# A change to a kernel

A Trainium2 kernel in raw Bass. Each change is traced through the code before it is run; then its result is given, and at the end why.

## The inputs

From the reference program:

~~~python
D_MODEL = 1024
BATCH = 1
SEQ = 256
DEPTH = 2
N_MIXERS = 2
HEAD_DIM = 64
N_Q_HEADS = D_MODEL // HEAD_DIM
N_KV_HEADS = N_Q_HEADS // 4
GQA_GROUP = N_Q_HEADS // N_KV_HEADS
WINDOW = 128
BLOCK = 128
ROT_DIM = HEAD_DIM // 4
ROPE_THETA = 500000.0
LRU_WIDTH = D_MODEL
LRU_BLOCKS = 4
LRU_BLOCK_W = LRU_WIDTH // LRU_BLOCKS
CONV_WIDTH = 4
CONV_LEFT = 2
LRU_C = 8.0
N_EXPERTS = 16
EXPERT_FF = D_MODEL
CAPACITY_FACTOR = 2
LN_EPS = 1e-5
ALPHA = (2 * DEPTH) ** 0.25
BETA = (8 * DEPTH) ** -0.25
N_ATTN_LAYERS = (DEPTH + 1) // 2
N_LRU_LAYERS = DEPTH // 2
GRID_W = 64
CTX_LEN = 256
DEEPNORM_ALPHA = (2 * DEPTH) ** 0.25
DEEPNORM_BETA = (8 * DEPTH) ** -0.25
LN_EPS_2 = 1e-6
N_EVEN = (DEPTH + 1) // 2
N_ODD = DEPTH // 2
GLA_HEADS = 4
GLA_DK = 64
GLA_DV = 128
GLA_QK_W = GLA_HEADS * GLA_DK
GLA_V_W = GLA_HEADS * GLA_DV
GLA_GATE_RANK = 16
GLA_TAU = 16.0
GLA_CHUNK = 64
MLA_HEADS = 8
MLA_NOPE = 64
MLA_ROPE = 32
MLA_V = 64
MLA_Q_RANK = 256
MLA_KV_RANK = 128
Q_BLOCK = 128
def setup_inputs(seed=0):
    out = dict(first_inputs(seed))
    for name, value in second_inputs(seed + 1).items():
        if name != "x":
            out[name + "_2"] = value
    return out
def setup_inputs(seed=0):
    import zlib
    import numpy as np
    out = dict(_drawn_inputs(seed))
    spreads = {}
    factors = {'attn_sink': 8.0,
     'lru_b_rgate': 8.0,
     'lru_b_igate': 8.0,
     'ctx_2': 3.227,
     'ada_b_2': 4.372,
     'gla_b_2': 7.516,
     'gla_norm_g_2': 8.0,
     'mla_q_norm_g_2': 8.0,
     'mla_w_uq_2': 3.756,
     'mla_kv_norm_g_2': 8.0,
     'sgu_b_2': 4.807}
    for name, (base, spread) in spreads.items():
        noise = np.random.default_rng([zlib.crc32(name.encode()), seed]).standard_normal(out[name].shape)
        drawn = base * np.exp(spread * noise) if base else spread * noise
        out[name] = __import__('jax').numpy.asarray(drawn.astype(out[name].dtype))
    for name, factor in factors.items():
        out[name] = (out[name] * factor).astype(out[name].dtype)
    return out
~~~

## The kernel

This version passes the check below. Parts that the changes do not touch are left out, as marked.

~~~python
from contextlib import ExitStack
import numpy as np
import concourse.bass as bass
from concourse import mybir
F32 = mybir.dt.float32
U32 = mybir.dt.uint32
F32R = mybir.dt.float32r
ACT = mybir.ActivationFunctionType
ALU = mybir.AluOpType
AX = mybir.AxisListType
P = 128
D = 1024
S = 256
H = S // P
# ... lines 15 to 20 left out
SLOTS = 7
# ... lines 22 to 31 left out
PACK = P // CAP
# ... lines 33 to 37 left out
GH, GK, GV, GR, GCH = 4, 64, 128, 16, 64
GTAU = 16.0
NCH = S // GCH
# ... lines 41 to 85 left out
    same = (s_ // GCH) == (t_ // GCH)
# ... lines 87 to 89 left out
    row, col = (token // 64).astype(np.float32), (token % 64).astype(np.float32)
# ... lines 91 to 105 left out
    def tell(self, name, *events, by=1):
        self.count[name] = self.count.get(name, 0) + by
        for event in events:
            self.value[event] = (self.sem(name), self.count[name])
        return self.sem(name), by
    def after(self, *event):
        if self.counting:
            return self.value.get(event, (None, 0))
        return self.value[event]
# ... lines 115 to 117 left out
    def then_inc(self, sem, by):
        return self
# ... lines 120 to 124 left out
        self.engine, self.counting, self.passed = engine, counting, {}
# ... lines 126 to 129 left out
    def wait_ge(self, sem, value):
        if self.counting or value <= self.passed.get(id(sem), 0):
            return
        self.passed[id(sem)] = value
        self.engine.wait_ge(sem, value)
# ... lines 135 to 147 left out
        self.copy, self.activation = pick(engine.copy), pick(engine.activation)
# ... lines 149 to 151 left out
class Memory:
    def __init__(self, nc):
        self.nc, self.base, self.at = nc, -(-nc.sbuf_base // 32) * 32, 0
        self.size = (nc.sbuf_top - self.base) // 4
    def place(self, name, at, dims, dt=F32):
        n = int(np.prod(dims))
        assert at + n <= self.size, (name, at + n, self.size)
        handle = self.nc.alloc_sbuf_tensor_at(name, [P, *dims], dt, offset=self.base + 4 * at)
        return handle[tuple(slice(None) for _ in range(len(dims) + 1))]
# ... lines 161 to 169 left out
def units():
    order, occupant, state = [], {}, {"slots": list(range(SLOTS)), "at": 0}
# ... lines 172 to 182 left out
    def expert_units(layer):
        step = 0
# ... lines 185 to 197 left out
        at = state["at"] % SLOTS
# ... lines 199 to 217 left out
    for i, (name, _) in enumerate(EVEN_W):
# ... lines 219 to 227 left out
    for name, _ in ODD_W:
# ... lines 229 to 233 left out
class Program:
    def __init__(self, nc, sig, buf, dram, out, rows_dram, counting):
        self.nc, self.sig, self.B, self.d, self.out, self.rows_dram = nc, sig, buf, dram, out, rows_dram
        sig.counting, sig.count = counting, {}
# ... lines 238 to 257 left out
        at = {n: slot for n, slot, _ in self.B.units}
# ... lines 259 to 263 left out
        sig, a = self.sig, self.a
        raw, hi = self.plain(name), self.B.slot_r[self.B.place_of[f"{name}_hi"]]
        before = self.B.before_of[f"{name}_hi"]
# ... lines 267 to 273 left out
        sig, v = self.sig, self.v
# ... lines 275 to 287 left out
        for _ in range(n):
            self.pe.matmul(bank[:, 0:P], self.B.ident, self.B.ident, start=True, stop=True)
    def turn_x_tensor(self, stage, banks):
        sig, pe, x = self.sig, self.pe, self.B.x
        for half in range(H):
# ... lines 293 to 300 left out
        sig, a = self.sig, self.a
# ... lines 302 to 306 left out
        sig, v = self.sig, self.v
# ... lines 308 to 313 left out
    def out_part_tensor(self, stage, banks, y, y_event, names, free, half, tiles):
        sig, pe = self.sig, self.pe
        w = [self.plain(name).rearrange("p (t c) -> p t c", t=T) for name in names]
        rows = slice(half * P, (half + 1) * P)
# ... lines 318 to 329 left out
        sig, pe = self.sig, self.pe
# ... lines 331 to 339 left out
        sig, a, d = self.sig, self.a, self.d
        _, gain, bias, i = next(s for s in STAGES if s[0] == stage)
# ... lines 342 to 345 left out
        sig, v, B = self.sig, self.v, self.B
# ... lines 347 to 350 left out
        sig, v, B = self.sig, self.v, self.B
        x = B.x[:, half, :]
        one = slice(half, half + 1)
# ... lines 354 to 364 left out
        sig, g, B = self.sig, self.g, self.B
        one = slice(half, half + 1)
# ... lines 367 to 370 left out
        sig, v, x = self.sig, self.v, self.B.x
        for half in range(H):
# ... lines 373 to 380 left out
        sig, sp, d, B = self.sig, self.sp, self.d, self.B
        sp.dma_start(B.ident, d["k_ident"]).then_inc(*sig.tell("ident_loaded", ("ident",), by=16))
        x_rows = d["x"].rearrange("o (h p) d -> p (o h) d", p=P)
        for half in range(H):
            sp.dma_start(B.x[:, half, :], x_rows[:, half, :]).then_inc(*sig.tell(f"x{half}_loaded", ("x", "input", half), by=16))
        for name, slot, before in B.units:
# ... lines 387 to 401 left out
        for half in range(H):
# ... lines 403 to 406 left out
        sig, sp, d, B = self.sig, self.sp, self.d, self.B
# ... lines 408 to 410 left out
    def unit_parts(self, name, slot):
        d = self.d
        tiles = lambda w, c0, c: w.rearrange("(p t) n -> p t n", t=T)[:, :, c0:c0 + c]
# ... lines 414 to 422 left out
        if name.startswith("gu"):
            layer, e, k = (int(i) for i in name[2:].split("_"))
            rows = d["moe_w_gate_up"][layer][e].rearrange("(p t) n -> p t n", t=T)
            return [(slot.rearrange("p (t n) -> p t n", t=2), rows[:, 2 * k:2 * k + 2, :])]
        if name.startswith("down"):
            layer, e, k = (int(i) for i in name[4:].split("_"))
            rows = d["moe_w_down"][layer][e].rearrange("(j c s) n -> c j (s n)", j=PACK, s=2)
# ... lines 430 to 449 left out
    def feature_pair(self, stage, name, w, cols, h, bank, width=P):
        sig, pe = self.sig, self.pe
# ... lines 452 to 458 left out
    def token_half(self, stage, name, w, c, n, h, half, bank):
        sig, pe = self.sig, self.pe
        rows = slice(half * P, (half + 1) * P)
# ... lines 462 to 472 left out
    def attention_tensor(self):
        sig, pe, B, K = self.sig, self.pe, self.B, self.B.bank
# ... lines 475 to 478 left out
        for t in range(T):
            pe.wait_ge(*sig.after("weights", "qkv2", t // 2))
            pe.wait_ge(*sig.after("features", "attention", t // 2))
            for half in range(H):
                rows = slice(half * P, (half + 1) * P)
# ... lines 484 to 506 left out
        for half in range(H):
# ... lines 508 to 512 left out
        vals = B.qkv[:, :, 768 + 512:]
# ... lines 514 to 573 left out
        sig, v, B = self.sig, self.v, self.B
# ... lines 575 to 589 left out
        sig, v, B, K = self.sig, self.v, self.B, self.B.bank
# ... lines 591 to 595 left out
        v.tensor_copy(*self.take_qkv(2, 1)).then_inc(*sig.tell("vector_moved", ("qkv_taken", 2, 1)))
# ... lines 597 to 603 left out
        v.tensor_copy(*self.take_qkv(0, 1)).then_inc(*sig.tell("vector_moved", ("qkv_taken", 0, 1)))
        for c, half in ((2, 0), (2, 1), (0, 0), (0, 1)):
# ... lines 606 to 608 left out
        v.tensor_copy(B.columns, K[6][:, 0:96]).then_inc(*sig.tell("vector_moved", ("columns",)))
        v.wait_ge(*sig.after("qT_turned", 0))
        v.tensor_copy(B.qT[:, 0:2, :].rearrange("p a b -> p (a b)"), K[self.QT_BANKS[0]]).then_inc(*sig.tell("vector_moved", ("qT", 0)))
        v.wait_ge(*sig.after("qkv", 1, 1))
        v.tensor_copy(*self.take_qkv(1, 1)).then_inc(*sig.tell("vector_moved", ("qkv_taken", 1, 1)))
# ... lines 614 to 641 left out
                v.tensor_copy(B.qT[:, 4:6, :].rearrange("p a b -> p (a b)"), K[self.QT_BANKS[2]]).then_inc(*sig.tell("vector_moved", ("qT", 2)))
# ... lines 643 to 645 left out
                v.tensor_copy(B.o[:, i // 2, :], K[self.O_BANKS[i // 2 % 2]][:, 0:S]).then_inc(*sig.tell("vector_moved", ("o", i // 2)))
        self.residual_vector("attention", [K[i] for i in self.OUT_BANKS])
    def attention_scalar(self):
        sig, a, B, K, d = self.sig, self.a, self.B, self.B.bank, self.d
# ... lines 650 to 690 left out
        sig, g, B, d = self.sig, self.g, self.B, self.d
# ... lines 692 to 694 left out
        for dd in range(2):
            g.dma_start(B.w2[dd * GR:(dd + 1) * GR, dd * 256:(dd + 1) * 256], d["gla_w2_2"][0, dd]).then_inc(
                *sig.tell("gate_weights_loaded", ("w2",), by=16))
        for name, key, at in COLUMNS:
# ... lines 699 to 704 left out
        for half in range(H):
            self.norm_pool("attention", half)
    def modulation_tensor(self, layer, c):
        sig, pe, B = self.sig, self.pe, self.B
        w = self.plain(f"ada{layer}{c}").rearrange("p (t c) -> p t c", t=T)
        bank = B.bank[6 + c // 4][:, c % 4 * P:c % 4 * P + P]
# ... lines 711 to 717 left out
        sig, v, B = self.sig, self.v, self.B
# ... lines 719 to 727 left out
        sig, g, B = self.sig, self.g, self.B
# ... lines 729 to 733 left out
    def modulation_store_pool(self, layer):
        sig, g, B = self.sig, self.g, self.B
        g.wait_ge(*sig.after("ada_rows", layer))
        rows = self.rows_dram[layer].rearrange("r (c j n) -> r j c n", j=PACK, n=P)
# ... lines 738 to 745 left out
        sig, v, B = self.sig, self.v, self.B
# ... lines 747 to 758 left out
        sig, pe, B = self.sig, self.pe, self.B
        for _ in range(14):
# ... lines 761 to 788 left out
        for half in range(H):
            tokens(f"v0{half}", "ctx_kv", wk, 256, 256, half)
        yield
        for half in range(H):
# ... lines 793 to 800 left out
        for half in range(H):
# ... lines 802 to 812 left out
        for dd in range(2):
# ... lines 814 to 832 left out
        sig, v, B = self.sig, self.v, self.B
        for _ in range(6):
# ... lines 835 to 839 left out
        for _ in range(6):
            yield
        v.wait_ge(*sig.after("ctx_loaded"))
        for half in range(H):
# ... lines 844 to 852 left out
        for half in range(H):
# ... lines 854 to 887 left out
        for dd in range(2):
# ... lines 889 to 920 left out
        sig, a, B = self.sig, self.a, self.B
        for _ in range(14 + 4):
# ... lines 923 to 945 left out
        for dd in range(2):
# ... lines 947 to 962 left out
        sig, g, B, d = self.sig, self.g, self.B, self.d
        self.modulation_store_pool(0)
        for _ in range(7):
# ... lines 966 to 969 left out
        for _ in range(7):
# ... lines 971 to 973 left out
        for _ in range(4 + 5):
# ... lines 975 to 979 left out
        sig, a = self.sig, self.a
# ... lines 981 to 985 left out
        sig, v = self.sig, self.v
# ... lines 987 to 989 left out
        sig, g = self.sig, self.g
# ... lines 991 to 993 left out
        sig, v = self.sig, self.v
        self.rms_vector(f"{who}_latent", ss, KVR)
        v.wait_ge(*sig.after("root_mean", f"{who}_latent"))
        for half in range(H):
# ... lines 998 to 1000 left out
        sig, pe, B = self.sig, self.pe, self.B
        pe.wait_ge(*sig.after("latents_scaled", who))
        for half in range(H):
# ... lines 1004 to 1012 left out
        pe, B = self.pe, self.B
# ... lines 1014 to 1023 left out
        sig, a = self.sig, self.a
# ... lines 1025 to 1032 left out
        sig, v = self.sig, self.v
# ... lines 1034 to 1038 left out
        sig, pe, B, K = self.sig, self.pe, self.B, self.B.bank
# ... lines 1040 to 1045 left out
        for half in range(H):
            pe.wait_ge(*sig.after("x", BEFORE[stage], half))
        for half in range(H):
# ... lines 1049 to 1055 left out
        for half in range(H):
# ... lines 1057 to 1063 left out
        for half in range(H):
# ... lines 1065 to 1068 left out
        for half in range(H):
# ... lines 1070 to 1085 left out
        for half in range(H):
# ... lines 1087 to 1158 left out
        sig, v, B, K = self.sig, self.v, self.B, self.B.bank
# ... lines 1160 to 1175 left out
        for half in range(H):
# ... lines 1177 to 1183 left out
        for _ in range(CAP // 8):
# ... lines 1185 to 1198 left out
        for half in range(H):
# ... lines 1200 to 1203 left out
        for half in range(H):
# ... lines 1205 to 1210 left out
            v.tensor_copy(B.xs[:, t, :], K[(2, 3, 4, 0, 1)[t % 5]]).then_inc(*sig.tell("vector_moved", ("gathered", stage, t)))
        v.wait_ge(*sig.after("back_turned", stage, 1))
        v.tensor_copy(B.back[:, 2:4, :].rearrange("p a b -> p (a b)"), K[1]).then_inc(*sig.tell("vector_moved", ("back", stage, 1)))
        for half in range(H):
# ... lines 1215 to 1368 left out
    def recurrent_vector(self):
# ... lines 1370 to 1386 left out
        for pair in range(0, T, 2):
            for j in range(CW):
                for f in (pair, pair + 1):
                    tap = B.padded[:, f, j:j + S]
                    if j == 0:
                        v.wait_ge(*sig.after("lru_input", f // 2))
                        v.tensor_scalar(B.xc[:, f, :], tap, self.column("conv_w", f), self.column("conv_b", f), ALU.mult,
                                        ALU.add).then_inc(*sig.tell("convolved", ("conv", f)))
                    else:
                        v.wait_ge(*sig.after("conv", f))
                        v.scalar_tensor_tensor(B.xc[:, f, :], tap, self.column("conv_w", 8 * j + f), B.xc[:, f, :], ALU.mult,
                                               ALU.add).then_inc(*sig.tell("convolved", ("conv", f)))
        def decays(z):
            for f in range(0, T, 2):
# ... lines 1401 to 1405 left out
                v.scalar_tensor_tensor(B.R[z][:, f:f + 2, :], B.two[k], 1.0, B.R[z][:, f:f + 2, :], ALU.add, ALU.mult).then_inc(
                    *sig.tell("grown", ("grown", z)))
        def scans(z):
# ... lines 1409 to 1416 left out
            for f in range(T):
                v.wait_ge(*sig.after("scan_in", z, f))
                v.tensor_tensor_scan(B.R[z][:, f, back], B.a_buf[z][:, f, back], B.I[z][:, f, back], 0.0, ALU.mult, ALU.add).then_inc(
                    *sig.tell("scan_steps", ("scanned", z, f), ("free", "decay_room")))
                if z == 1:
                    v.wait_ge(*sig.after("scanned", 1, f))
                    v.tensor_tensor(B.R[0][:, f, :], B.R[0][:, f, :], B.R[1][:, f, :], ALU.add).then_inc(*sig.tell("lru_outputs"))
# ... lines 1424 to 1434 left out
    def recurrent_scalar(self):
# ... lines 1436 to 1440 left out
        def inputs(unit, first, job):
            for i in (0, 2):
                a.wait_ge(*sig.after("lru", unit, i))
                f, bank = first + i, self.lru_bank(job + i // 2)
                if unit in ("lru2", "lru3"):
                    a.copy(B.padded[:, f:f + 2, 2:S + 2], bank.rearrange("p (a b) -> p a b", a=2)).then_inc(
# ... lines 1447 to 1513 left out
    def modulated_vector(self, stage, banks, slot, hi, lo):
# ... lines 1515 to 1521 left out
        for half in range(H):
            v.wait_ge(*sig.after("flat_mean", stage, half))
            v.tensor_scalar(B.flat_var[:, half:half + 1], B.flat_mv[:, half, 1:2], EPS_SECOND, None, ALU.add).then_inc(
# ... lines 1525 to 1529 left out
        v.wait_ge(*sig.after("modulation", 0 if stage == "even" else 1))
        for pair in (0, 2):
            v.wait_ge(*sig.after("flat_turned", stage, pair))
            for t in (2 * pair, 2 * pair + 1):
                v.tensor_scalar(lo[:, t, :], banks[pair][:, (t % 2) * S:(t % 2 + 1) * S], B.mod[:, slot, 1, t:t + 1],
                                B.mod[:, slot, 0, t:t + 1], ALU.mult, ALU.add).then_inc(*sig.tell("modulated", ("modulated", stage, pair)))
# ... lines 1536 to 1540 left out
    def modulated_scalar(self, stage, banks, slot, hi, lo):
        sig, a, B = self.sig, self.a, self.B
        a.wait_ge(*sig.after("modulation", 0 if stage == "even" else 1))
# ... lines 1544 to 1548 left out
        for pair in range(T // 2):
            both = slice(2 * pair, 2 * pair + 2)
            a.wait_ge(*sig.after("modulated", stage, pair))
            a.copy(hi[:, both, :], lo[:, both, :]).then_inc(*sig.tell("h_rounded", ("h_rounded", stage, pair)))
# ... lines 1553 to 1559 left out
    def gated_residual_vector(self, stage, banks, gate, tmp):
        sig, v, x = self.sig, self.v, self.B.x
        v.wait_ge(*sig.after("gate_row", stage))
        for half in range(H):
            for c in range(2):
# ... lines 1565 to 1570 left out
                v.scalar_tensor_tensor(xs, xs, ALPHA, tmp[c], ALU.mult, ALU.add).then_inc(*sig.tell("summed", ("summed", stage, half, c)))
# ... lines 1572 to 1604 left out
    def even_free(self, job):
# ... lines 1606 to 1608 left out
        elif i >= 2:
            pe.wait_ge(*sig.after("modulated", "even", i - 2))
# ... lines 1611 to 1621 left out
    def even_tensor(self):
# ... lines 1623 to 1628 left out
        def run(job):
# ... lines 1630 to 1633 left out
            if job in ("cq", "ckr", "v"):
                c, n = {"cq": (32, QR), "ckr": (32 + QR, CKR), "v": (0, 512)}[job]
                for half in range(H):
                    self.even_free(f"{job}{half}")
                    last = self.token_half("even", name, w, c, n, h, half, self.even_bank(f"{job}{half}"))
                    last.then_inc(*sig.tell("projected", ("even", f"{job}{half}"), *free))
# ... lines 1640 to 1646 left out
            last.then_inc(*sig.tell("projected", ("even", job), *free))
# ... lines 1648 to 1650 left out
    def even_out(self):
        B = self.B
        return ("even", [B.bank[i] for i in self.EVEN_OUT], B.yT, lambda j: ("gla_y", j) if j < GH else ("mla_y", j - GH),
                ("even_out0", "even_out1"), (("o_gla", 0), ("o_gla", 1), ("gla_y", 1), ("gla_y", 3)))
    def even_take(self, job):
# ... lines 1656 to 1661 left out
        if job in ("v0", "v1"):
            return B.vals[:, int(job[1]), :], bank
        dst = {"q": B.qT_gla, "k": B.kT_gla, "gg0": B.ggT[:, 0:2, :], "gg2": B.ggT[:, 2:4, :], "mg0": B.mgT[:, 0:2, :],
               "mg2": B.mgT[:, 2:4, :]}[job]
        return dst.rearrange("p a b -> p (a b)"), bank
    def even_vector(self):
        sig, v, B, K = self.sig, self.v, self.B, self.B.bank
        self.modulated_vector("even", K, 0, B.h_hi["even"], B.h_raw["even"])
# ... lines 1670 to 1672 left out
        def run(job):
            for j in {"cq": ("cq1",), "ckr": ("ckr1",), "q": ("q",), "v": ("v1",)}.get(job, ()):
                v.wait_ge(*sig.after("even", j))
                if j == "q":
                    v.tensor_scalar(*self.even_take(j), GK ** -0.5, None, ALU.mult).then_inc(*sig.tell("vector_moved", ("even_taken", j)))
                else:
                    v.tensor_copy(*self.even_take(j)).then_inc(*sig.tell("vector_moved", ("even_taken", j)))
        self.even_order("vector", run, self.split_weights_vector, self.linear_vector(), self.latent_vector())
        self.gated_residual_vector("even", [K[i] for i in self.EVEN_OUT], B.even_gate, B.even_tmp)
    def even_scalar(self):
        sig, a, B, K = self.sig, self.a, self.B, self.B.bank
        self.norm_rows_scalar("even")
        for dst, key in ((B.reset, "k_reset"), (B.tri, "k_tri")):
            a.dma_start(dst, self.d[key]).then_inc(*sig.tell("chunk_tables_loaded", ("chunk_tables",), by=16))
        self.modulated_scalar("even", K, 0, B.h_hi["even"], B.h_raw["even"])
# ... lines 1688 to 1690 left out
        def run(job):
            for j in {"lr": ("lr",), "cq": ("cq0",), "ckr": ("ckr0",), "k": ("k",), "v": ("v0",)}.get(job, (job,)):
                if job == "q":
                    continue
                a.wait_ge(*sig.after("even", j))
                if j[0:2] in ("gg", "mg"):
                    a.activation(*self.even_take(j), ACT.Silu).then_inc(*sig.tell("scalar_moved", ("even_taken", j)))
                else:
                    a.copy(*self.even_take(j)).then_inc(*sig.tell("scalar_moved", ("even_taken", j)))
        self.even_order("scalar", run, self.split_weights_scalar, self.linear_scalar(), self.latent_scalar())
    def even_pool(self):
        self.modulated_pool("even")
# ... lines 1703 to 1708 stand in the diff
            self.beside_free(f"gate{i}")
            pe.wait_ge(*sig.after("even_taken", "lr"))
            self.log_gates_tensor(self.beside_bank(f"gate{i}"), i, B.lrT).then_inc(*sig.tell("side_products", ("beside", f"gate{i}")))
        yield
        pe.wait_ge(*sig.after("even_taken", "v1"))
        for job in ("gg0", "gg2", "mg0"):
            pe.wait_ge(*sig.after("even_taken", job))
        for dd in range(2):
            banks = [K[(0, 1, 3, 0)[2 * dd + k]] for k in range(2)]
            pe.wait_ge(*sig.after("decayed", dd))
            if dd:
                pe.wait_ge(*sig.after("att", 0, 0))
            for i in range(2):
                for half in range(H):
                    hs = slice(half * P, (half + 1) * P)
                    for k in range(2):
                        r = slice(64 * k, 64 * k + 64)
                        last = pe.matmul(banks[k][:, (2 * i + half) * P:(2 * i + half + 1) * P], B.ke[dd][r, i, hs], B.qe[dd][r, i, hs],
                                         start=True, stop=True)
                        if i == 1 and half == H - 1:
                            last.then_inc(*sig.tell("mixed", ("att_product", dd, k)))
            yield
            bank = K[(2, 1)[dd]]
            if dd:
                pe.wait_ge(*sig.after("att", 0, 1))
            for half in range(H):
                for i in range(2):
                    o = half * S + i * P
                    last = pe.transpose(bank[:, o:o + P], B.kend[dd][:, i, half * P:(half + 1) * P], B.ident)
            last.then_inc(*sig.tell("mixed", ("kend_turned", dd)))
            yield
        out = (K[2], K[3])
        pe.wait_ge(*sig.after("kendT", 0))
        pe.wait_ge(*sig.after("att", 1, 0))
        pe.wait_ge(*sig.after("even_taken", "v0"))
        pe.wait_ge(*sig.after("even_taken", "v1"))
        started = [False, False]
        for half in range(H):
            for dd in range(2):
                for h in range(GH):
                    pe.wait_ge(*sig.after("att", dd, h % 2))
# ... lines 1750 to 1782 stand in the diff
        pe.wait_ge(*sig.after("o_normed"))
        for half in range(H):
            for pair in range(2):
                for h in (2 * pair, 2 * pair + 1):
                    o = (h % 2) * S + half * P
                    last = pe.transpose(K[pair][:, o:o + P], B.o_gla[:, half, h * GV:(h + 1) * GV], B.ident)
                if half == 1:
                    last.then_inc(*sig.tell("mixed", ("gla_turned", pair)))
# ... lines 1791 to 1796 left out
    def linear_vector(self):
        sig, v, B, K = self.sig, self.v, self.B, self.B.bank
        for i in (0, 2):
            v.wait_ge(*sig.after("beside", f"gate{i}"))
            self.log_gates_bias_vector(self.beside_bank(f"gate{i}"), i, B.z_gla).then_inc(
                *sig.tell("vector_moved", ("beside_taken", f"gate{i}"), ("gates_biased", "even", i)))
        yield
        v.wait_ge(*sig.after("log_terms", "even"))
        v.scalar_tensor_tensor(B.z_gla, B.z_gla, 0.0, B.t_gla, ALU.min, ALU.subtract).then_inc(*sig.tell("log_gates", ("log_gates", "even")))
        yield
        v.wait_ge(*sig.after("chunk_tables"))
        v.wait_ge(*sig.after("log_gates", "even"))
        for dd in range(2):
            for i in range(2):
                back = slice(None) if dd == 0 else slice(None, None, -1)
                v.tensor_tensor_scan(B.bT[:, 2 * dd + i, :][:, back], B.reset[:, dd, :][:, back], B.z_gla[:, 2 * dd + i, :][:, back], 0.0,
                                     ALU.mult, ALU.add).then_inc(*sig.tell("cumulated", ("cumulated",)))
        yield
        v.wait_ge(*sig.after("cumulated"))
        for dd in range(2):
            chunks = lambda ap: ap.rearrange("p i (c t) -> p (i c) t", c=NCH)
            b = chunks(B.bT[:, 2 * dd:2 * dd + 2, :])
            mid = b[:, :, (GCH // 2 - 1 if dd == 0 else GCH // 2)].unsqueeze(2).to_broadcast([P, 2 * NCH, GCH])
            end = b[:, :, (GCH - 1 if dd == 0 else 0)].unsqueeze(2).to_broadcast([P, 2 * NCH, GCH])
            v.tensor_tensor(chunks(B.qe[dd]), b, mid, ALU.subtract).then_inc(*sig.tell("exponents", ("exponents", dd)))
            v.tensor_tensor(chunks(B.kend[dd]), b, end, ALU.subtract).then_inc(*sig.tell("exponents", ("exponents", dd)))
        yield
        for dd in range(2):
            v.wait_ge(*sig.after("decay_exp", dd))
            v.wait_ge(*sig.after("even_taken", "q"))
            v.wait_ge(*sig.after("even_taken", "k"))
            for buf, src in ((B.kend[dd], B.kT_gla), (B.ke[dd], B.kT_gla), (B.qe[dd], B.qT_gla), (B.qb[dd], B.qT_gla)):
                v.tensor_tensor(buf, buf, src, ALU.mult).then_inc(*sig.tell("decayed", ("decayed", dd)))
        yield
# ... lines 1831 to 1837 stand in the diff
                v.wait_ge(*sig.after("att_product", dd, k))
                for i in range(2):
                    for half in range(H):
                        c = (2 * i + half) * P
                        v.copy_predicated(B.att[dd][:, 2 * i + k, half * P:(half + 1) * P], B.tri[:, dd, :], bank[:, c:c + P]).then_inc(
                            *sig.tell("att_masked", ("att", dd, k)))
# ... lines 1844 to 1874 stand in the diff
        by_head = lambda ap: ap.rearrange("p a (h n) -> p (a h) n", h=GH)
        v.wait_ge(*sig.after("gla_squares"))
        v.tensor_reduce(B.gla_ss, by_head(B.gla_junk), AX.X, ALU.add).then_inc(*sig.tell("squares_summed", ("squares", "gla")))
        self.rms_vector("gla", B.gla_ss, GV)
        yield
        v.wait_ge(*sig.after("root_mean", "gla"))
        v.wait_ge(*sig.after("o_gla", 0))
        v.wait_ge(*sig.after("o_gla", 1))
        v.tensor_tensor(by_head(B.o_gla), by_head(B.o_gla), B.gla_r.unsqueeze(2).to_broadcast([P, H * GH, GV]), ALU.mult).then_inc(
# ... lines 1884 to 1892 left out
    def linear_scalar(self):
        sig, a, B, K = self.sig, self.a, self.B, self.B.bank
        for i in (0, 2):
            a.wait_ge(*sig.after("gates_biased", "even", i))
# ... lines 1897 to 1900 left out
        a.activation(B.t_gla, B.t_gla, ACT.Ln, bias=1.0).then_inc(*sig.tell("log_terms", ("log_terms", "even")))
        yield
        yield
        for dd in range(2):
            last = B.bT[:, 2 * dd:2 * dd + 2, :].rearrange("p i (c t) -> p (i c) t", c=NCH)[:, :, (GCH - 1 if dd == 0 else 0)]
# ... lines 1906 to 1908 left out
            a.activation(B.qe[dd], B.qe[dd], ACT.Exp, scale=1.0 / GTAU).then_inc(*sig.tell("decay_exp"))
            a.activation(B.kend[dd], B.kend[dd], ACT.Exp, scale=-1.0 / GTAU).then_inc(*sig.tell("decay_exp"))
            a.activation(B.qb[dd], B.bT[:, 2 * dd:2 * dd + 2, :], ACT.Exp, scale=1.0 / GTAU).then_inc(*sig.tell("decay_exp"))
            a.activation(B.end[:, dd, :], last, ACT.Exp, scale=1.0 / GTAU).then_inc(*sig.tell("decay_exp", ("decay_exp", dd)))
            yield
        for dd in range(2):
            yield
# ... lines 1916 to 1922 stand in the diff
        for half in range(H):
            a.wait_ge(*sig.after("o_gla", half))
            a.activation(B.gla_junk[:, half, :], B.o_gla[:, half, :], ACT.Square).then_inc(*sig.tell("gla_squares", ("gla_squares",)))
        for _ in range(4):
            yield
        a.wait_ge(*sig.after("gla_turned", 1))
        a.wait_ge(*sig.after("ada_stored", 0))
# ... lines 1930 to 1941 stand in the diff
        sig, pe, B, K = self.sig, self.pe, self.B, self.B.bank
        yield
        self.beside_free("lat")
        self.turned_latents_tensor(self.beside_bank("lat"), B.ckr, "even").then_inc(*sig.tell("side_products", ("beside", "lat")))
        yield
        self.beside_free("cqT")
# ... lines 1948 to 1976 left out
        for job in ("mg2", "v0"):
# ... lines 1978 to 1981 left out
        for j in range(MH // 2):
            for kind in range(2):
# ... lines 1984 to 1996 left out
                last.then_inc(*sig.tell("mixed", ("latent", n)))
# ... lines 1998 to 2034 left out
    def latent_vector(self):
# ... lines 2036 to 2058 left out
        v.tensor_copy(B.qr[:, 1, :], self.beside_bank("qr1")[:, 0:MH * MR]).then_inc(*sig.tell("vector_moved", ("beside_taken", "qr1")))
# ... lines 2060 to 2070 left out
        for j in range(MH // 2):
# ... lines 2072 to 2077 left out
            v.tensor_copy(B.kT_lat[MN:MQ, n + 1, :], B.krT).then_inc(*sig.tell("vector_moved", ("heads_lat", n + 1, 2)))
            yield
        for kt in (1, 3):
            n = MH + kt
            v.wait_ge(*sig.after("latent", n))
            v.tensor_copy(B.vals_lat[:, kt, :], K[4 + n % 4]).then_inc(*sig.tell("vector_moved", ("latent_taken", n)))
        yield
        for n in range(NB + 4):
# ... lines 2086 to 2098 left out
            if n >= 6 and n % 4 == 2:
                j = n // 4 - 1
                v.wait_ge(*sig.after("values_lat", j))
                v.wait_ge(*sig.after("even_taken", "mg0" if j < 2 else "mg2"))
# ... lines 2103 to 2105 left out
    def latent_scalar(self):
# ... lines 2107 to 2117 left out
        a.copy(B.qr[:, 0, :], self.beside_bank("qr0")[:, 0:MH * MR]).then_inc(*sig.tell("scalar_moved", ("beside_taken", "qr0")))
        yield
        yield
        for b in range(2):
            a.wait_ge(*sig.after("beside", f"qrT{b}"))
            for i in (1, 3):
                a.copy(B.qT_lat[MN:MQ, 4 * b + i, :], self.beside_bank(f"qrT{b}")[MR * i:MR * (i + 1), 0:S]).then_inc(
# ... lines 2125 to 2127 left out
        for j in range(MH // 2):
            n = 2 * j + 1
            a.wait_ge(*sig.after("latent", n))
            for i in range(2):
                a.copy(B.kT_lat[0:MN, 2 * j + i, :], K[4 + n % 4][64 * i:64 * i + 64, :]).then_inc(
                    *sig.tell("scalar_moved", ("latent_taken", n), ("heads_lat", 2 * j + i, 1)))
            a.wait_ge(*sig.after("latT"))
            a.copy(B.kT_lat[MN:MQ, 2 * j, :], B.krT).then_inc(*sig.tell("scalar_moved", ("heads_lat", 2 * j, 2)))
            yield
        for kt in (0, 2):
            n = MH + kt
            a.wait_ge(*sig.after("latent", n))
            a.copy(B.vals_lat[:, kt, :], K[4 + n % 4]).then_inc(*sig.tell("scalar_moved", ("latent_taken", n)))
        yield
        for n in range(NB + 4):
# ... lines 2143 to 2148 left out
            if 2 <= n < NB + 2:
# ... lines 2150 to 2154 left out
                a.copy(B.pT_lat[h % 4][:, :, half * P:(half + 1) * P], self.latent_bank("t", i).rearrange("p (a b) -> p a b", a=KT)).then_inc(
# ... lines 2156 to 2161 left out
    def rotate_vector(self, heads, n, tmp, ready0, ready1, name, event):
# ... lines 2163 to 2166 left out
        for half in range(H):
# ... lines 2168 to 2176 left out
            v.tensor_tensor(b, tmp[2], tmp[3], ALU.add).then_inc(*sig.tell(name, event(half)))
            v.wait_ge(*sig.now(name))
    def odd_tensor(self):
# ... lines 2180 to 2203 left out
        last.then_inc(*sig.tell("mixed", ("sgu_turned",)))
        for n in range(2 * NG):
# ... lines 2206 to 2210 left out
            if n % 2 == 0:
# ... lines 2212 to 2214 left out
                last.then_inc(*sig.tell("mixed", ("fc_product", g)))
            else:
# ... lines 2217 to 2220 left out
                last.then_inc(*sig.tell("mixed", ("fr_product", g)))
        pe.wait_ge(*sig.after("sguT"))
        pe.wait_ge(*sig.after("v_normed"))
        for g in range(NG):
# ... lines 2225 to 2229 left out
            last.then_inc(*sig.tell("mixed", ("sgu_product", g)))
# ... lines 2231 to 2233 left out
    def odd_vector(self):
# ... lines 2235 to 2239 left out
        v.tensor_copy(B.fT[:, 2:4, :].rearrange("p a b -> p (a b)"), K[5]).then_inc(*sig.tell("vector_moved", ("odd_taken", 1)))
# ... lines 2241 to 2244 left out
        v.tensor_copy(B.sguT.rearrange("p a b -> p (a b)"), K[6]).then_inc(*sig.tell("vector_moved", ("sguT",)))
# ... lines 2246 to 2254 left out
        v.tensor_scalar(B.v_var, B.v_mv[:, :, 1], 1.0, EPS_SECOND, ALU.mult, ALU.add).then_inc(*sig.tell("v_variance", ("v_variance",)))
# ... lines 2256 to 2268 left out
        for g in range(NG):
            y = B.yT_odd[:, NG + g, :]
            v.wait_ge(*sig.after("sgu_product", g))
            v.tensor_tensor(y.rearrange("p (h t) -> p h t", h=H), K[(7 + 2 * NG + g) % 8][:, 0:S].rearrange("p (h t) -> p h t", h=H),
                            B.sgu_b[:, g * P:(g + 1) * P].unsqueeze(1).to_broadcast([P, H, P]), ALU.add).then_inc(*sig.tell("sgu_steps"))
# ... lines 2274 to 2280 left out
    def odd_scalar(self):
# ... lines 2282 to 2294 left out
        a.copy(flat(B.fT[:, 0:2, :]), K[4]).then_inc(*sig.tell("scalar_moved", ("odd_taken", 0)))
# ... lines 2296 to 2310 left out
        for g in range(0, NG, 2):
            a.wait_ge(*sig.after("fc_product", g))
            a.copy(B.fc[:, :, g * 2 * P:(g + 1) * 2 * P], K[(7 + 2 * g) % 8].rearrange("p (a b) -> p a b", a=H)).then_inc(
# ... lines 2314 to 2358 left out
def buffers(nc, ctx):
# ... lines 2360 to 2400 left out
    B.back = M.place("back", xT_at, [NE // PACK, S])
# ... lines 2402 to 2406 left out
    B.place, B.gated = M.take("place", H, NE), M.take("gated", H, NE * CAP)
# ... lines 2408 to 2411 left out
    B.ada_rows = M.place("ada_rows", M.at, [NA, P])
# ... lines 2413 to 2423 left out
    B.ctx_kT, B.ctx_vals, B.ctx_lrT = M.take("ctx_kT", 2, S), M.take("ctx_vals", H, GH * GV), M.take("ctx_lrT", S)
# ... lines 2425 to 2432 left out
    B.I = [M.take("i0", T, S), M.place("i1", padded_at, [T, S])]
# ... lines 2434 to 2442 left out
    B.qT_gla, B.kT_gla = M.take("gla_qT", 2, S), M.take("gla_kT", 2, S)
    B.even_tmp = [M.place(f"even_tmp{i}", at + 512 * i, [512]) for i in range(2)]
    at = M.at
    B.vals, B.even_gate = M.take("gla_values", H, GH * GV), M.place("gate0", at, [D])
    B.ggT, B.lrT = M.take("ggT", GH, S), M.take("lrT", S)
    h_at = M.at
# ... lines 2449 to 2455 stand in the diff
    B.flat_rstd, B.flat_var, B.flat = M.take("flat_rstd", H), M.take("flat_var", H), M.take("flat", H, D)
    M.at = flat_at
    B.bT = M.take("bT", 4, S)
    top = M.at
    B.z_gla, B.t_gla = M.take("gla_z", 4, S), M.take("gla_t", 4, S)
    M.at = top
    B.end = M.take("decay_end", 2, 8)
    B.ke, B.qe, B.kend, B.qb = ([M.take(f"{n}{dd}", 2, S) for dd in range(2)] for n in ("ke", "qe", "kend", "qb"))
    B.o_gla, B.gla_junk = M.take("gla_out", H, GH * GV), M.place("gla_squares", flat_at, [H, GH * GV])
# ... lines 2465 to 2476 left out
    B.pT_lat += [M.place(f"mla_pT{2 + dd}", h_at + 2048 + 1024 * dd, [KT, S]) for dd in range(2)]
# ... lines 2478 to 2486 left out
    B.fc = M.place("fc", fc_at, [H, 2 * NG * P])
# ... lines 2488 to 2493 left out
def build(nc, dram, out):
    with ExitStack() as ctx:
        rows_dram = [nc.dram_tensor(f"ada_rows{i}", [2, 3 * D], F32, kind="Internal").ap() for i in range(DEPTH)]
        sig, buf = Signals(nc, ctx), buffers(nc, ctx)
        for counting in (True, False):
            Program(nc, sig, buf, dram, out, rows_dram, counting).build()
# ... lines 2500 to 2516 left out
~~~

## The check

Each version is built for the chip and then run in the instruction-level simulator with its race detector on. The run must end, and the outputs must be finite and agree with the reference within bounds. A version can fail by a data race, a semaphore race, a deadlock, NaN or inf, wrong values, a read of memory that it has not written, or a refusal by the build. The simulator fills memory that was never written with NaN and refuses most reads of bytes that still belong to an earlier tile. The race detector takes semaphore waits and drains, with what follows from them, as order. Queue order serves between TensorE's matmuls and transposes, except in the row-tile case below; on another engine it does not order a compute instruction's write after an earlier compute instruction's read, whatever the distance. It also counts as data races, when nothing orders them, two engines on one PSUM bank and 32-partition quadrant, reads included; two matmuls from different row tiles of one tiling mode into one bank and quadrant; and two Pool instructions in which different Q7 cores both read or both write the same 16 partitions, the cores being counted from each operand's start partition. A wait on an engine's compute instruction covers its earlier compute instructions. Most reads of SBUF or PSUM bytes last written under another tensor's name are refused, padding included.

## Change 1, to the kernel above

~~~diff
--- before.py
+++ after.py
@@ -1703,6 +1703,8 @@
         self.even_order("pool", None, None, self.linear_pool(), self.latent_pool())
         for half in range(H):
             self.norm_pool("even", half)
+    def state(self, dd, step):
+        return self.B.state[dd][step % 2] if step else self.B.state0[:, dd]
     def linear_tensor(self):
         sig, pe, B, K = self.sig, self.pe, self.B, self.B.bank
         for i in (0, 2):
@@ -1750,33 +1752,55 @@
                     pe.matmul(out[half][:, h * GV:(h + 1) * GV], B.att[dd][:, h, half * P:(half + 1) * P],
                               B.vals[:, half, h * GV:(h + 1) * GV], start=not started[half], stop=False, skip_group_check=True)
                     started[half] = True
-            yield
-        for step in range(NCH):
-            chunks = (step, NCH - 1 - step)
+            if half == 0:
+                yield
+        def chunk(dd, step):
+            return step if dd == 0 else NCH - 1 - step
+        def products(step):
+            for i in range(2):
+                for kk in range(2):
+                    for dd in range(2):
+                        c = chunk(dd, step)
+                        rows, at = slice(64 * (c % 2), 64 * (c % 2) + 64), c // 2 * S + i * P + 64 * kk
+                        last = pe.matmul(K[dd][64 * kk:64 * kk + 64, step % 2 * S + i * P:step % 2 * S + (i + 1) * P],
+                                         B.kend[dd].rearrange("p a b -> p (a b)")[rows, at:at + 64],
+                                         B.vals[rows, c // 2, (2 * i + kk) * GV:(2 * i + kk + 1) * GV], start=True, stop=True)
+                        if (i, kk) == (1, 1):
+                            last.then_inc(*sig.tell("mixed", ("state_product", dd, step)))
+        def reads(step, kk):
             for dd in range(2):
-                pe.wait_ge(*sig.after("state", dd, step))
+                pe.wait_ge(*(sig.after("state", dd, step) if step else sig.after("states")))
+            r = slice(64 * kk, 64 * kk + 64)
             for i in range(2):
-                for dd, c in enumerate(chunks):
-                    rows = slice(64 * (c % 2), 64 * (c % 2) + 64)
-                    last = pe.matmul(out[c // 2][rows, i * 256:(i + 1) * 256], B.qb[dd][:, i, c * GCH:(c + 1) * GCH],
-                                     B.state[dd][step % 2][:, i, :], start=False, stop=(step == NCH - 1), skip_group_check=True)
+                for dd in range(2):
+                    c = chunk(dd, step)
+                    last = pe.matmul(out[c // 2][64 * (c % 2):64 * (c % 2) + 64, (2 * i + kk) * GV:(2 * i + kk + 1) * GV],
+                                     B.qb[dd][r, i, c * GCH:(c + 1) * GCH], self.state(dd, step)[r, i, :], start=False,
+                                     stop=(step == NCH - 1), skip_group_check=True)
                     if i == 1:
-                        last.then_inc(*sig.tell("mixed", ("state_read", dd, step)))
-            if step == NCH - 1:
-                break
-            if step == 0:
-                pe.wait_ge(*sig.after("att", 1, 1))
-                pe.wait_ge(*sig.after("kendT", 1))
-            for i in range(2):
-                for dd, c in enumerate(chunks):
-                    rows, half = slice(64 * (c % 2), 64 * (c % 2) + 64), c // 2
-                    last = pe.matmul(K[dd][:, i * 256:(i + 1) * 256],
-                                     B.kend[dd].rearrange("p a b -> p (a b)")[rows, half * S + i * P:half * S + (i + 1) * P],
-                                     B.vals[rows, half, i * 256:(i + 1) * 256], start=True, stop=True)
-                    if i == 1:
-                        last.then_inc(*sig.tell("mixed", ("state_product", dd, step)))
-            yield
-        for _ in range(3):
+                        last.then_inc(*sig.tell("mixed", ("state_read", dd, step, kk), ("state_read", dd, step)))
+        pe.wait_ge(*sig.after("att", 1, 1))
+        pe.wait_ge(*sig.after("kendT", 1))
+        products(0)
+        products(1)
+        yield
+        reads(0, 0)
+        yield
+        reads(0, 1)
+        reads(1, 1)
+        for dd in range(2):
+            pe.wait_ge(*sig.after("state", dd, 2))
+        products(2)
+        yield
+        reads(1, 0)
+        reads(2, 0)
+        yield
+        reads(2, 1)
+        reads(3, 1)
+        yield
+        reads(3, 0)
+        yield
+        for _ in range(2):
             yield
         pe.wait_ge(*sig.after("state", 0, NCH - 1))
         pe.wait_ge(*sig.after("state", 1, NCH - 1))
@@ -1831,7 +1855,6 @@
         v.wait_ge(*sig.after("even", "mg2"))
         for dd in range(2):
             v.memset(B.att[dd], 0.0).then_inc(*sig.tell("zeroed", ("zeroed", dd)))
-        for dd in range(2):
             v.wait_ge(*sig.after("zeroed", dd))
             for k in range(2):
                 bank = K[(0, 1, 3, 0)[2 * dd + k]]
@@ -1844,31 +1867,26 @@
             yield
             if dd == 0:
                 yield
+        yield
+        yield
         v.wait_ge(*sig.after("states"))
-        v.wait_ge(*sig.after("states_zeroed"))
-        for dd in range(2):
-            for k in range(2):
-                r = slice(64 * k, 64 * k + 64)
-                v.tensor_copy(B.state[dd][0][r, :, k * GV:(k + 1) * GV], B.state0[r, dd, :, :]).then_inc(
-                    *sig.tell("states_moved", ("state", dd, 0)))
-        for _ in range(3):
-            yield
         for step in range(NCH - 1):
             for dd in range(2):
                 c = step if dd == 0 else NCH - 1 - step
-                cur, nxt = B.state[dd][step % 2], B.state[dd][(step + 1) % 2]
-                v.wait_ge(*sig.after("state_product", dd, step))
-                v.wait_ge(*sig.after("state", dd, step))
+                cur, nxt = self.state(dd, step), self.state(dd, step + 1)
+                v.wait_ge(*sig.after("state_product", dd, max(step, 1)))
                 if step:
-                    v.wait_ge(*sig.after("state_read", dd, step - 1))
+                    v.wait_ge(*sig.after("state", dd, step))
+                if step >= 2:
+                    v.wait_ge(*sig.after("state_read", dd, step - 1, 1))
+                    v.wait_ge(*sig.after("state_read", dd, step - 1, 0))
                 for i in range(2):
-                    for kk in range(2):
-                        r = slice(64 * kk, 64 * kk + 64)
-                        v.scalar_tensor_tensor(nxt[r, i, kk * GV:(kk + 1) * GV], cur[r, i, kk * GV:(kk + 1) * GV],
-                                               B.end[r, dd, i * NCH + c:i * NCH + c + 1],
-                                               K[dd][r, i * 256 + kk * GV:i * 256 + (kk + 1) * GV], ALU.mult, ALU.add).then_inc(
-                            *sig.tell("states_moved", ("state", dd, step + 1)))
-            yield
+                    v.scalar_tensor_tensor(nxt[:, i, :], cur[:, i, :], B.end[:, dd, i * NCH + c:i * NCH + c + 1],
+                                           K[dd][:, step % 2 * S + i * P:step % 2 * S + (i + 1) * P], ALU.mult, ALU.add).then_inc(
+                        *sig.tell("states_moved", ("state", dd, step + 1)))
+            yield
+        yield
+        yield
         v.wait_ge(*sig.after("state_read", 1, NCH - 1))
         v.tensor_copy(B.o_gla[:, 1, :], K[3]).then_inc(*sig.tell("vector_moved", ("o_gla", 1)))
         yield
@@ -1916,7 +1934,7 @@
             a.wait_ge(*sig.after("kend_turned", dd))
             a.copy(B.kend[dd].rearrange("p a b -> p (a b)"), K[(2, 1)[dd]]).then_inc(*sig.tell("scalar_moved", ("kendT", dd)))
             yield
-        for _ in range(5):
+        for _ in range(6):
             yield
         a.wait_ge(*sig.after("state_read", 1, NCH - 1))
         a.copy(B.o_gla[:, 0, :], K[2]).then_inc(*sig.tell("scalar_moved", ("o_gla", 0)))
@@ -1930,12 +1948,6 @@
         a.dma_start(B.even_gate, self.rows_dram[0][0, 2 * D:3 * D].partition_broadcast(P)).then_inc(
             *sig.tell("gate0_row_loaded", ("gate_row", "even"), by=16))
     def linear_pool(self):
-        sig, g, B = self.sig, self.g, self.B
-        yield
-        g.wait_ge(*sig.after("even", "mg2"))
-        for dd in range(2):
-            for i in range(2):
-                g.memset(B.state[dd][i], 0.0).then_inc(*sig.tell("states_zeroed", ("states_zeroed",)))
         yield
         self.rms_pool("gla", self.B.gla_ss, self.B.gla_r)
     def latent_tensor(self):
@@ -2449,7 +2461,7 @@
     B.h_hi, B.h_raw, B.h_lo = {}, {}, {}
     _, B.h_hi["even"] = M.take_both("even_h_hi", T, S)
     B.h_raw["even"], B.h_lo["even"] = M.take_both("even_h", T, S)
-    B.state = [[M.place(f"state{dd}{i}", h_at + 512 * (2 * dd + i), [2, 2 * GV]) for i in range(2)] for dd in range(2)]
+    B.state = [[M.place(f"state{dd}{i}", h_at + 256 * (2 * dd + i), [2, GV]) for i in range(2)] for dd in range(2)]
     B.att = [M.place(f"att{dd}", h_at + 2048 + 1024 * dd, [4, 2 * P]) for dd in range(2)]
     flat_at = M.at
     B.flat_stats, B.flat_mv = M.take("flat_stats", H, 12), M.take("flat_mv", H, 2)
~~~

### Trace

1. Hunks in order.
- New `state(dd, step)`: `B.state[dd][step % 2]` for step > 0, `B.state0[:, dd]` for step 0.
- `linear_tensor`: state products become 64×64-weight matmuls into `K[dd]` quadrant pairs. Reads become 64-row matmuls into `out = (K[2], K[3])`, reordered by `kk`. The events are `state_product` and `state_read`, on the semaphore `mixed`.
- `linear_vector`: the `att` memset loop merges with the masking loop.
- `linear_vector`: the `state0` copy and the `states_zeroed` wait go. The update becomes two 128-partition ops per (dd, step), with new waits and yields.
- `linear_scalar`: 5 yields become 6.
- `linear_pool`: the state memsets go, and with them the wait on `("even","mg2")`.
- `B.state`: shape `[2, GV]`, offsets `h_at + 256*(2dd+i)`.

2. Layout and shapes. The four state buffers take 256 words each, at h_at+0, 256, 512 and 768, which is disjoint and below `att` at h_at+2048. The old copy read `B.state0[r, dd, :, :]` into a `[64, 2, GV]` slice, so `state0[:, dd]` is `[128, 2, 128]`, the new state shape. Does a state buffer get read before it is written? `state[dd][1]` is written at step 0, `[0]` at step 1 and `[1]` again at step 2. Each write covers all 128 partitions and both i. The reads wait on `("state", dd, step)`, so the memsets are no longer needed.

3. Values of `products`. For step 0, dd 0 has c=0, rows 0:64, at = i·128+64kk. dd 1 has c=3, rows 64:128, at = 256+i·128+64kk. After the transpose, `kend` holds tokens on partitions and column `half*S + i*P + feature`. The 64 columns at 64kk are the keys of head 2i+kk, matched with `vals` columns (2i+kk)·128. The output goes to `K[dd][64kk:+64, step%2·256 + i·128]`. Each matmul is a single start/stop group. The later `start=True` clears bits only and leaves data, so products(0) in columns 0:256 survives products(1) in columns 256:512. The vector read `K[dd][:, step%2*S + i*P ...]` uses the same columns.

4. Row tiles into K[0] and K[1]. The Trainium skill, "PSUM — Partial Sum Buffer", states that different row tiles of one tiling mode may not write one bank and quadrant at the same time, and that software must synchronise them. Queue order does not serve across row tiles under the check.
- products(0): dd 0, c=0, rows 0:64 into K[0]. dd 1, c=3, rows 64:128 into K[1]. The two row tiles go to different banks, which is fine within the step.
- products(1): dd 0, c=1, `rows = slice(64, 128)` into K[0]. dd 1, c=2, rows 0:64 into K[1].

So K[0] partitions 0:64 (kk=0, quadrants 0 and 1) receive a 64×64-tile matmul from row tile 0 in products(0) and one from row tile 64 in products(1). The same holds for partitions 64:128, and for K[1] with the tiles swapped. The columns differ (0:256 against 256:512), but the rule is per bank and quadrant.

5. Is there a wait between them? The code reads
`products(0)`
`products(1)`
with nothing between, not even a `yield`, so no other generator can emit an instruction there. `products` itself holds no `wait_ge`. The preceding waits, `("att",1,1)` and `("kendT",1)`, come before both calls and cover neither. The increments `("state_product", dd, 0)` sit on the last matmuls of products(0), but TensorE never waits on them before products(1). In the old code each step began with `pe.wait_ge(("state", dd, step))`, which followed the vector wait on the previous `state_product`, and that chain ordered the change of row tile. The chain is gone for steps 0 to 1. The first matmul of products(1) (i=0, kk=0, dd=0, rows 64:128, K[0][0:64]) is unordered against the products(0) matmuls with kk=0, dd=0 (rows 0:64, K[0][0:64]). This is a PSUM conflict of the kind the check counts as a data race, and it occurs on every schedule.

6. products(2): dd 0 has c=2, rows 0:64, and follows products(1) at rows 64:128 in K[0]. `pe.wait_ge(("state", dd, 2))` follows vector step 1, which followed `v.wait_ge(("state_product", dd, 1))`. That orders the row tile change and also the overwrite of columns 0:256 after the vector reads of steps 0 and 1.

7. Vector against TensorE on K[dd]. Steps 0 and 1 wait on `state_product` step `max(step,1)` = 1. For dd 0 that increment is on the last K[0] matmul, and the one later matmul writes K[1]. Step 2 waits on product 2. No vector read overlaps a TensorE write of the same bank.

8. Row tiles in `reads`, where r = 64kk is the row tile.
- reads(0,0) and reads(0,1): dd 0 writes K[2][0:64] from row tile 0 and then from row tile 64. dd 1 writes K[3][64:128] likewise. The wait on `("states")` in reads(0,1) has already been passed, so `wait_ge` emits nothing. Only a `yield` lies between them. Whether the interleaved latent work emits a wait that covers reads(0,0) is in `even_order` and `latent_tensor`, which are left out.
- reads(1,1) then reads(1,0), reads(2,0) then reads(2,1), and reads(3,1) then reads(3,0) follow the same pattern across a yield.
- reads(0,1) then reads(1,1) share a row tile, as do reads(1,0) then reads(2,0).

These are possible further conflicts of the same class, all issued after the one in step 5.

9. Accumulation in `out`. The reads use `start=False` on columns that the attention matmuls already wrote on all 128 partitions, so the bits are set and the reads add. Head 2i+kk pairs `qb[r, i]` with `state[r, i, :]`, which matches the product layout.

10. Write after read on the state. Step 2 writes `state[dd][1]`, which reads(1,·) read. The waits on `("state_read", dd, 1, 1)` and `("state_read", dd, 1, 0)` cover both. The vector's own step 1 read of that buffer is covered by `("state", dd, 2)`. `("state_read", 1, 3)` ends up naming the last matmul of reads(3,0), so the `o_gla` copies follow all writes to K[2] and K[3].

11. Removed Pool wait on `("even","mg2")`. It protected the `h` region under the state. The vector keeps `v.wait_ge(("even","mg2"))` ahead of its first state write, so that protection stays.

12. Deadlock. TensorE waits for state 1 in reads(1,1), and the vector needs only product 1, which is already issued. State 2 needs product 1 as well. State 3 needs product 2, reads(1,1) and reads(1,0), all issued before reads(3,1). The printed lines hold no cycle. The yield alignment with the latent generators depends on `even_order`, which is left out.

13. Weighing. The back-to-back products(0) and products(1) write the same quadrants of K[0] and K[1] from opposite row tiles with no semaphore between them. That fault is certain and is met first. The alternating-`kk` reads are possible later faults of the same kind. Values and initialisation hold. The expected result is a data race reported at the first matmul of products(1).

Verdict before the run: it fails with a data race (chance of passing: 6 in 100).

### Result

The version failed with a data race.

~~~text
PsumBankConflict: PSUM bank conflict (core 0): PE WRITE(bank0) and the earlier PE WRITE(bank0) both use PSUM bank 0, partitions 0-31, and nothing orders them: the earlier instruction is PE instruction #4322 and engine PE is only synchronized with PE instructions through #4297. PSUM collision: two Tensor Engine matmuls from different row tiles (stationary operands at SBUF partitions 0 and 64, tiling mode 64x64) write the same PSUM bank quadrant (partitions 0-63 and 0-63) without ordering. The PE array runs different row tiles of one tiling mode concurrently; on trn2 this is NRT error 1004 (PSUM_COLLISION) at 4 or more fp32 columns per matmul and silently wrong sums at 1-2 columns.
Prior Instruction I-5735 :  PE Matmult out=[dt.float32@bank0_set+128:[[512, 64], [1, 128]]] in=[dt.float32@gla_values_183_set+256:[[1024, 64], [1, 128]], dt.float32@kend0_210_set+128:[[512, 64], [1, 64]]] start_tensor_calc=True stop_tensor_calc=True tile_size=(64, 64) tile_position=(0, 0) 
Current Instruction I-5739 :  PE Matmult out=[dt.float32@bank0_set+256:[[512, 64], [1, 128]]] in=[dt.float32@gla_values_183_set+65536:[[1024, 64], [1, 128]], dt.float32@kend0_210_set+32768:[[512, 64], [1, 64]]] start_tensor_calc=True stop_tensor_calc=True tile_size=(64, 64) tile_position=(64, 0) 
~~~

## Trying a fix

Step 5 found this: I-5735 is products(0), kend0 rows 0:64, and I-5739 is products(1), rows 64:128, both on bank0; PE is synchronized only through #4297, before #4322. TensorE must wait on its own `state_product`; step 8's `kk` switches need the same from `state_read`.

~~~diff
--- before.py
+++ after.py
@@ -1771,4 +1771,6 @@
             for dd in range(2):
                 pe.wait_ge(*(sig.after("state", dd, step) if step else sig.after("states")))
+            if kk != step % 2:
+                pe.wait_ge(*sig.after("state_read", 1, step, step % 2))
             r = slice(64 * kk, 64 * kk + 64)
             for i in range(2):
@@ -1783,4 +1785,5 @@
         pe.wait_ge(*sig.after("kendT", 1))
         products(0)
+        pe.wait_ge(*sig.after("state_product", 1, 0))
         products(1)
         yield
~~~

The first wait completes every matmul of products(0) before the row tiles swap. In reads, the row tile changes exactly where `kk != step % 2`, and the second wait covers the earlier half of that step. Both events come from earlier TensorE instructions, so no cycle arises, and no count or space changes. The remaining risk is a hidden fault in the yield alignment or the left-out latent work; it weighs less than the closed conflict. Chance of passing: 84 in 100.

The patched version passed the check.

The pass confirms the first wait for `products(0)` and `products(1)`, and no second fault showed; the patched version was not run on a chip. The patch cures the fault, giving up the overlap of TensorE matmuls across each wait. The statement that the `kk` switches "need the same" rests on the left-out latent work, whose waits might already cover some of them. The waits in `reads` were not tested alone.

## Why change 1 failed

The rule comes from the message and from the Trainium skill, "PSUM — Partial Sum Buffer": different row tiles of one tiling mode may not write one bank and quadrant unsynchronised. Before the change, the wait on `("state", dd, step)` ordered the products, and each state read took all 128 rows, so its row tile did not alternate.

A chip is exposed too: that page reports error 1004 from 4 fp32 columns up, and these matmuls write 128 (not run).

The trace in hindsight. Steps 4 and 5 decided it. Step 8 left the conflicts among `reads` open because `even_order` and most of `latent_tensor` are left out. The runs do not settle them: the first stopped at the products, and the patched version waits at each change of `kk`. Step 2 inferred the shape of `state0` from the removed copy, its allocation being left out. Step 12 left the yield alignment to `even_order`; the patched version ran to its end with the yields unchanged.

To carry over. When a change moves matmuls of fewer than 128 rows next to each other or drops a wait between them, list each matmul's operand start partition against its output bank and quadrant. A change between row tiles of one tiling mode within one bank and quadrant needs an order from semaphore waits or drains, or a separate bank, even with disjoint columns.
